# A change to a kernel

A Trainium2 kernel in Tile. Each change is traced through the code before it is run; then its result is given, and at the end why.

## The inputs

From the reference program:

~~~python
D_MODEL = 1024
BATCH = 1
SEQ = 256
DEPTH = 1
CTX_LEN = 256
GRID_W = 64
POOL_WINDOWS = (2, 4, 8, 16)
POOL_GROUPS = len(POOL_WINDOWS)
POOL_GROUP_DIM = 128
POOL_WIDTH = POOL_GROUPS * POOL_GROUP_DIM
GLA_HEADS = 4
GLA_DK = D_MODEL // 2
GLA_DV = D_MODEL
GLA_HK = GLA_DK // GLA_HEADS
GLA_HV = GLA_DV // GLA_HEADS
GLA_GATE_RANK = 16
GLA_GATE_NORMALIZER = 16.0
GLA_CHUNK = 64
N_BRANCHES = 2
IN_WIDTHS = (POOL_WIDTH, GLA_DK, GLA_DK, GLA_DV, GLA_DV, N_BRANCHES * D_MODEL, 2 * GLA_GATE_RANK)
IN_SPLITS = tuple(int(s) for s in np.cumsum(IN_WIDTHS)[:-1])
D_IN = int(sum(IN_WIDTHS))
N_GROUPS = 4
EXPERTS_PER_GROUP = 8
N_EXPERTS = N_GROUPS * EXPERTS_PER_GROUP
TOP_K_IN_GROUP = 2
D_EXPERT = D_MODEL // 2
MOD_CHUNKS = 6
EPS = 1e-6
DEPTH_2 = 2
CHUNK = 64
RMS_EPS = 1e-6
DN_WIDTH = D_MODEL // 2
DN_DHEAD = 128
DN_HEADS = DN_WIDTH // DN_DHEAD
DN_CONV = 4
SA_WIDTH = D_MODEL // 4
SA_DHEAD = 64
SA_HEADS = SA_WIDTH // SA_DHEAD
SA_DKV = SA_DHEAD
IDX_HEADS = 4
def setup_inputs(seed=0):
    out = dict(first_inputs(seed))
    for name, value in second_inputs(seed + 1).items():
        if name != "x":
            out[name + "_2"] = value
    return out
def setup_inputs(seed=0):
    import zlib
    import numpy as np
    out = dict(_drawn_inputs(seed))
    spreads = {}
    factors = {'router_grp_b': 8.0,
     'router_exp_b': 4.342,
     'hg_lb_2': 8.0,
     'hg_norm_2': 10.397,
     'gla_onorm_g': 2.914,
     'dn_norm_2': 5.892,
     'g_ffn_post_2': 3.044}
    for name, (base, spread) in spreads.items():
        noise = np.random.default_rng([zlib.crc32(name.encode()), seed]).standard_normal(out[name].shape)
        drawn = base * np.exp(spread * noise) if base else spread * noise
        out[name] = jnp.asarray(drawn.astype(out[name].dtype))
    for name, factor in factors.items():
        out[name] = (out[name] * factor).astype(out[name].dtype)
    return out
~~~

## The kernel

This version passes the check below. Parts that the changes do not touch are left out, as marked.

~~~python
import contextlib
import itertools
import numpy as _np
import concourse.bass as bass
import concourse.tile as tile
from concourse import mybir
F32 = mybir.dt.float32
F32R = mybir.dt.float32r
BF16 = mybir.dt.bfloat16
I32 = mybir.dt.int32
AF = mybir.ActivationFunctionType
OP = mybir.AluOpType
AX = mybir.AxisListType
P = 128
S = 256
D = 1024
KJ = D // P
EPS = 1e-6
BIG = 3.0e38
N_EXP = 32
CAP = 64
D_FF = 2816
def _consts():
# ... lines 24 to 47 left out
    return names, _np.concatenate([_np.asarray(c[n], _np.float32) for n in names], axis=1)
# ... lines 49 to 53 left out
class K:
    stages = ("b1", "moe", "b2")
    def __init__(self, tc, ins, out, dbg=None):
        self.tc, self.nc, self.i, self.out, self.dbg = tc, tc.nc, ins, out, dbg or {}
# ... lines 58 to 60 left out
    def c(self, name):
        k = _CI[name]
        t, k = ((self.cst, k) if k < N_CONST1 else (self.cstb, k - N_CONST1) if k < N_CONST2
                else (self.cst2, k - N_CONST2))
        return t[:, k * P:(k + 1) * P]
    def wtile(self):
        return self.wst.tile([P, 2048], F32, name="w", tag="w")
# ... lines 68 to 79 left out
    def bk(self, user="dense"):
        return self.bank(next(self.rings[user]))
# ... lines 82 to 85 left out
    def level(self, k, order=None):
        tc = self.tc
        kept = tc.cur_priority
        tc.cur_priority = self.levels.get(k, self.base + 40000 * (order or self.now).index(k))
# ... lines 90 to 92 left out
    def rsq(self, v, scale=1.0, tag=""):
        V, pool = self.nc.vector, self.sml
        n = v.shape[-1]
        k2 = -_np.sign(scale) * (abs(scale) / 2) ** (1 / 3)
# ... lines 97 to 99 left out
        V.tensor_scalar(t.bitcast(I32), v.bitcast(I32), 1, None, op0=OP.logical_shift_right)
        magic = 0x5F3759DF + int(_np.log2(abs(k1)) * 2 ** 23) - 2 ** 31
        V.tensor_scalar(y.bitcast(I32), t.bitcast(I32), -1, magic, op0=OP.mult, op1=OP.add)
        def vy2():
            if n == 1:
                V.tensor_scalar(t, y, y, v, op0=OP.mult, op1=OP.mult)
            else:
                V.tensor_tensor(t, y, y, op=OP.mult)
                V.tensor_tensor(t, t, v, op=OP.mult)
        vy2()
        V.scalar_tensor_tensor(t, t, float(-10 / 3 * k1 ** 2), t, op0=OP.add, op1=OP.mult)
        V.scalar_tensor_tensor(y, t, float(5 * k1 ** 4), y, op0=OP.add, op1=OP.mult)
        vy2()
# ... lines 113 to 119 stand in the diff
        v = self.sml.tile([P, 1], F32, name="pv", tag=f"pv{tag}", bufs=2)
        for n in range(2):
            self.square(x[:, n * 512:(n + 1) * 512], ss[:, n:n + 1])
        self.nc.vector.tensor_scalar(v, ss[:, 0:1], ss[:, 1:2], D * EPS, op0=OP.add, op1=OP.add)
        return v
    normed0, first = None, []
    def diag(self, r, first=None):
        dg = self.sml.tile([P, P], F32, name="dg", tag="dg", bufs=2)
        ins = self.nc.vector.tensor_scalar(dg, self.c("ident"), r, None, op0=OP.mult).ins
        if first in self.hold:
            self.normed0 = ins
        return dg
    hold = (1,)
    def split(self, hi, lo, src):
        self.nc.scalar.copy(hi, src)
        with self.tc.issue_after(self.normed0) if self.normed0 else contextlib.nullcontext():
            self.nc.vector.tensor_sub(lo, src, hi.bitcast(F32))
    def hl(self, shape):
        hi = self.spl.tile([P, 1024], F32R, name="whi", tag="whi")
        lo = self.spl.tile([P, 1024], F32R, name="wlo", tag="wlo")
        n = shape[0] * shape[1]
        return [t[:, :n].rearrange("p (j c) -> p j c", j=shape[0]) for t in (hi, lo)]
    def mm(self, out, l, r, start=True, stop=True):
        return self.nc.tensor.matmul(out, l, r, start=start, stop=stop, skip_group_check=True)
# ... lines 144 to 147 left out
    def dense(self, view, pieces, X, evac, tokens=False, blocks=((0, P), (P, P)), apart=False, slot="w"):
        width = sum(n for _, n in pieces)
        kj = view.shape[1]
        w = self.slot(self.first.pop() if self.first else slot)[:, :kj * width].rearrange("p (j c) -> p j c", j=kj)
# ... lines 152 to 155 left out
        if not isinstance(X, list):
            X = [X]
        accs = [self.bk() for _ in X]
        def mms(a, xh, xl, hi, lo, j0):
            for n in range(2):
                for j in range(4):
                    k = j0 + j
                    first, last = k == 0 and n == 0, k == kj - 1
                    if tokens:
                        ts = slice(n * P, (n + 1) * P)
                        self.mm3(a[:, n * S:n * S + width], xh[:, k, ts], xl[:, k, ts], hi[:, j, :], lo[:, j, :],
                                 first, last)
                    else:
                        s0, m = blocks[n]
                        self.mm3(a[:m, n * S:(n + 1) * S], hi[:, j, s0:s0 + m], lo[:, j, s0:s0 + m],
                                 xh[:, k, :], xl[:, k, :], first, last)
        parts = []
        for j0 in range(0, kj, 4):
            hi, lo = self.hl((4, width))
            self.split(hi, lo, w[:, j0:j0 + 4, :])
            if apart:
                parts.append((hi, lo, j0))
            else:
                for a, (xh, xl) in zip(accs, X):
                    mms(a, xh, xl, hi, lo, j0)
        if apart:
            for a, (xh, xl) in zip(accs, X):
                for p in parts:
                    mms(a, xh, xl, *p)
        evac(*(a.rearrange("p (n t) -> p n t", n=2)[:, :, :width if tokens else S] for a in accs))
    def build(self):
        tc, nc = self.tc, self.nc
        with (tc.tile_pool(name="const", bufs=1) as self.cp,
              tc.tile_pool(name="spl", bufs=2) as self.spl,
              tc.tile_pool(name="sml", bufs=1) as self.sml,
              tc.tile_pool(name="wst", bufs=2) as self.wst,
              tc.tile_pool(name="ps", bufs=1, space=bass.MemoryType.PSUM) as self.psA):
# ... lines 193 to 222 left out
        return self.p8.tile([P, 2048], dt, name=name, tag=tag, bufs=self.n8[tag])
    def block1(self):
        tc = self.tc
        with (tc.tile_pool(name="p8", bufs=1) as self.p8,
              tc.tile_pool(name="b1c", bufs=1) as self.b1p):
            self.ring(dense=(0, 1, 2), h0=(3, 4), h1=(5, 6), la=(3, 4, 5, 6), mod=(7,), out=(3, 4, 5, 6), pre=(0, 1, 2))
            with tc.tile_pool(name="g1", bufs=1) as self.gp:
                oh, ol = self.mixer1()
            with tc.tile_pool(name="mx", bufs=1) as self.mx:
# ... lines 232 to 235 left out
    def mod_tile(self, ci, j, ps, w, sm_):
        wv = self.i["w_mod"][0].rearrange("(p j) c -> p j c", j=KJ)
# ... lines 238 to 241 left out
        ps = self.bk("pre")
# ... lines 243 to 249 left out
        V = self.nc.vector
# ... lines 251 to 262 left out
    def mixer1(self):
        nc, i, gp, bp = self.nc, self.i, self.gp, self.b1p
        V = nc.vector
# ... lines 266 to 268 left out
        with L("start"):
# ... lines 270 to 283 left out
            wv = i["w_in"][0].rearrange("(p j) c -> p j c", j=KJ)
# ... lines 285 to 332 left out
            A, B = T("A", (2, KJ)), T("B", (2, KJ))
# ... lines 334 to 340 left out
            CX = []
# ... lines 342 to 357 left out
                nc.tensor.transpose(ps[:, :16], rows, self.c("ident")[:16, :16])
                V.tensor_copy(col, ps[:, :16])
        C, X = CX
# ... lines 361 to 405 left out
        yh, yl = (T(n, (4, S), F32R) for n in ("yh", "yl"))
        pw = T("pw", (4, P))
# ... lines 408 to 430 left out
        self.g2b = bp.tile([P, D], F32, name="g2b")
        AB2 = bp.tile([P, 2, KJ], F32, name="AB2")
        self.A2, self.B2 = AB2[:, 0, :], AB2[:, 1, :]
# ... lines 434 to 453 left out
            self.mod_tile(ci, j, md["ps"], self.wtile(), sm_)
# ... lines 455 to 475 left out
        with L("end"):
            oh, ol = (h3(self.t8(n, "V", F32R)) for n in ("oh", "ol"))
# ... lines 478 to 490 left out
    def mixer1_out(self, oh, ol):
        nc, i = self.nc, self.i
        V = nc.vector
        h3 = lambda t: t.rearrange("p (j t) -> p j t", t=S)
        gates = self.gates
        with self.level("end", self.order1):
# ... lines 497 to 509 left out
            wv = i["w_o"][0].rearrange("(j p) c -> p j c", p=P)
            ys = [[self.bk("out") for n in range(2)] for t in range(2)]
            def mm(t, k, hi, lo):
                ts = slice(t * P, (t + 1) * P)
                for n in range(2):
                    cs = slice(n * 512, (n + 1) * 512)
                    self.last_mm = self.mm3(ys[t][n], mh[:, k, ts], ml[:, k, ts], hi[:, 0, cs], lo[:, 0, cs], k == 0, k == KJ - 1).ins
# ... lines 517 to 531 left out
            for t in range(2):
# ... lines 533 to 535 left out
                for n in range(2):
                    cs = slice(n * 512, (n + 1) * 512)
# ... lines 538 to 541 left out
        V = nc.vector
        ps = self.bk("la")
# ... lines 544 to 546 left out
        nc.scalar.activation(tmp, ps, AF.Abs, bias=b)
        V.tensor_scalar(la, ps, b, 0.0, op0=OP.add, op1=OP.min)
# ... lines 549 to 551 left out
        V.tensor_tensor(la, la, tmp, op=OP.subtract)
        G["la"][h, d] = la
    def gla_head(self, h, G):
        nc, T = self.nc, G["T"]
        V = nc.vector
        bk = lambda: self.bk(f"h{h % 2}")
# ... lines 558 to 561 left out
        for d in range(2):
# ... lines 563 to 566 left out
            last = c3(p[:, S:])[:, :, 63:64]
# ... lines 568 to 574 left out
            else:
                V.tensor_tensor(rem, p, la, op=OP.subtract)
                cum = p[:, :S]
                V.tensor_tensor(c3(cum), lb, c3(rem[:, S:]), op=OP.subtract)
            qe, ke = T("qe", (S,), tag="qk", bufs=8), T("ke", (S,), tag="qk", bufs=8)
            nc.scalar.activation(rem, rem, AF.Exp, scale=1.0 / 16)
            V.tensor_tensor(rem, rem, kh.rearrange("p w t -> p (w t)"), op=OP.mult)
            nc.scalar.activation(qe, cum, AF.Exp, scale=1.0 / 16)
            V.tensor_tensor(qe, qe, qh, op=OP.mult)
            nc.scalar.activation(ke, cum, AF.Exp, scale=-1.0 / 16)
            V.tensor_tensor(ke, ke, kh[:, 1, :], op=OP.mult)
            qd.append(qe)
            ki.append(ke)
            ps = bk()
            for t in range(4):
                nc.tensor.transpose(ps[:, t * P:(t + 1) * P], rem[:, t * P:(t + 1) * P], self.c("ident"))
            kr = T("krN", (512,), bufs=3)
            nc.scalar.copy(kr, ps)
# ... lines 593 to 596 left out
            nc.scalar.copy(s, ps[:, :S])
            order = (0, 1, 2, 3) if d == 0 else (3, 2, 1, 0)
            for n in order:
                st[d][n] = s
                if n == order[-1]:
                    break
                ps = bk()
                r = slice(64 * (n % 2), 64 * (n % 2) + 64)
# ... lines 605 to 609 left out
        for d in range(2):
            ps = bk()
            for t in range(2):
                ts = slice(t * P, (t + 1) * P)
# ... lines 614 to 617 left out
            V.copy_predicated(w(s), self.c(("tri", "trit")[d]).bitcast(I32)[:, None, :].to_broadcast([P, 2, P]),
                              w(ps[:, :S]))
            sc.append(s)
        V.tensor_tensor(sc[0], sc[0], sc[1], op=OP.add)
        ps = bk()
        for t in range(2):
            o = ps[:, t * S:(t + 1) * S]
            self.mm(o, sc[0][:, t * P:(t + 1) * P], vx[:, t, hs], True, False)
            for n in (2 * t, 2 * t + 1):
                r = slice(64 * (n % 2), 64 * (n % 2) + 64)
# ... lines 628 to 634 left out
        for t in range(2):
            V.scalar_tensor_tensor(sg[:, t, hs], ps[:, t * S:(t + 1) * S], y[:, t:t + 1], sg[:, t, hs],
                                   op0=OP.mult, op1=OP.mult)
    ahead = "SKmmmmmmVVCCXXwwx"
    ending = "SKmmmmmmVVCCXXSKmmmmmmV"
    n_mw = 6
    def mw(self, tag):
        return self.mx.tile([P, 2048], F32, name="mw", tag="mw", bufs=self.n_mw)
    def moe_setup(self):
        nc, i, mx = self.nc, self.i, self.mx
# ... lines 645 to 652 stand in the diff
                        self.wparts.append([wv[k][e0 + q, :, :, c * 256:(c + 1) * 256] for q in range(2)])
                else:
                    for j0 in (0, nj):
                        for q in range(2):
                            self.wparts.append([wv[k][e0 + q, :, j0:j0 + nj, :]])
        self.wparts.insert(-4, None)
        self.wready, self.wnext = [], 0
        full = len(self.wparts) // len(self.ahead) - 1
        self.wtags = itertools.chain(self.ahead * full, self.ending)
        self.vec2_load(mx)
        self.xh, self.xl = (mx.tile([P, 2, D], F32R, name=n) for n in ("xnh", "xnl"))
    def router(self):
        V = self.nc.vector
        ps = self.bk("pre")
        for j in range(KJ):
            self.mm(ps[:, :36], self.B2[:, j:j + 1].to_broadcast([P, P]), self.rw[:, j, :], j == 0, j == KJ - 1)
        V.tensor_tensor(self.rb, ps[:, :36], self.rb, op=OP.add)
        V.tensor_tensor(self.rw, self.rw, self.A2[:, :, None].to_broadcast([P, KJ, 36]), op=OP.mult)
    def wfetch(self, n=1, after=None):
        for _ in range(n):
            if self.wnext < len(self.wparts):
                src = self.wparts[self.wnext]
                self.wnext += 1
                w = self.slot(next(self.wtags))
                if src is None:
                    self.rows = w.rearrange("p (k c) -> p k c", k=2)
                    for k, r in enumerate((self.i["final_norm_g"][None, :], self.i["g_mix_pre_2"][0:1, :])):
                        self.load(self.rows[:, k, :], r.to_broadcast([P, D]))
                    self.nc.vector.tensor_tensor(self.rows[:, 1, :], self.rows[:, 0, :], self.rows[:, 1, :], op=OP.mult)
                    continue
                w = w.rearrange("p (q j c) -> p q j c", q=len(src), j=src[0].shape[1])
                with self.tc.issue_after(after) if after else contextlib.nullcontext():
                    for q, v in enumerate(src):
                        self.load(w[:, q], v)
                self.wready.append(w[:, 0] if len(src) == 1 else w)
    def moe(self):
        tc, nc, mx = self.tc, self.nc, self.mx
        self.phase()
        self.ring(pre=(0, 1, 2, 7), acc=(3, 4, 5, 6))
        self.wfetch(len(self.ahead) - 1 - self.wnext, self.last_load)
        xh, xl = self.xh, self.xl
        cw = mx.tile([P, 2, N_EXP], F32, name="cw")
        pos = mx.tile([P, 2, N_EXP], F32, name="pos")
        ovw = mx.tile([P, 2, N_EXP], F32, name="ovw")
        cnt = mx.tile([1, 1], I32, name="cnt")
        ohs = self.route(xh, xl, cw, pos, ovw, cnt)
        self.wfetch(1)
        self.experts(xh, xl, cw, pos, ovw, cnt, ohs)
        self.finish()
    def route(self, xh, xl, cw, pos, ovw, cnt):
        tc, nc, mx = self.tc, self.nc, self.mx
        V = nc.vector
        def tl(name, *shape):
            return mx.tile([P, *shape], F32, name=name, tag=name, bufs=2)
        sel = mx.tile([P, 2, N_EXP], F32, name="sel")
        late = []
        xTs = mx.tile([P, KJ, S], F32, name="xT", tag="xg")
        self.iota1 = mx.tile([P, CAP], F32, name="iota1")
        V.tensor_scalar(self.iota1, self.c("iota")[:, :CAP], 1.0, None, op0=OP.add)
        self.accs = [[self.bk("acc") for n in range(2)] for t in range(2)]
        rs, pl = [], []
        for t in range(2):
            x = self.x[:, t, :]
            xT = xTs[:, :, t * P:(t + 1) * P]
            rs.append(self.rsq(self.sums(x, "r"), D ** 0.5, "r"))
            for j0 in (0, 4):
                ps = self.bk("pre")
                with tc.issue_after(self.last_mm):
                    for j in range(4):
                        nc.tensor.transpose(ps[:, j * P:(j + 1) * P], x.rearrange("p (f j) -> p j f", j=KJ)[:, j0 + j, :],
                                            self.c("ident"))
                nc.scalar.copy(xT[:, j0:j0 + 4, :], ps.rearrange("p (j t) -> p j t", j=4))
            ps = self.bk("pre")
            pl.append(ps)
            for j in range(KJ):
                self.mm(ps[:, :36], xT[:, j, :], self.rw[:, j, :], j == 0, j == KJ - 1)
            with tc.issue_after(self.last_mm):
                for n in range(2):
                    self.mm(self.accs[t][n], self.c("ident"), x[:, n * 512:(n + 1) * 512], True, False)
        for t in range(2):
            r, ps = rs[t], pl[t]
            with tc.issue_after(self.x_done) if not t else contextlib.nullcontext():
# ... lines 735 to 737 left out
                gt, gr, mk, em, top, mr = (tl(n, w) for n, w in (("gt", 8), ("gr", 8), ("mk", 4), ("em", N_EXP), ("top", 8),
                                                                 ("mr", N_EXP)))
# ... lines 740 to 745 left out
                V.tensor_tensor(em.rearrange("p (g e) -> p g e", g=4), lg[:, 8:].rearrange("p (g e) -> p g e", g=4),
                                mk[:, :, None].to_broadcast([P, 4, 8]), op=OP.add)
                V.max(top, em)
                V.memset(top[:, 2:], BIG)
                V.match_replace(mr, top, em, -BIG)
                V.tensor_scalar(sel[:, t, :], mr, -0.5 * BIG, None, op0=OP.is_lt)
                ps = self.bk("pre")
                if t:
                    self.mm(ps[:, :N_EXP], self.c("ones"), sel[:, 0, :], True, False)
                self.mm(ps[:, :N_EXP], self.c("sfull"), sel[:, t, :], t == 0, True)
                V.scalar_tensor_tensor(pos[:, t, :], ps[:, :N_EXP], 1.0, sel[:, t, :], op0=OP.add, op1=OP.mult)
                late.append((lg, gt, gm, em, top))
# ... lines 758 to 766 stand in the diff
        ps = self.bk("pre")
        self.mm(ps[:1, :1], oc, self.c("ones")[:, :1])
        V.tensor_copy(cnt, ps[:1, :1])
        for t in range(2):
            lg, gt, gm, em, top = late[t]
            V.tensor_scalar(gm, gt[:, 0:1], -1.0, None, op0=OP.mult)
            ge, gs, es, tm = (tl(n, w) for n, w in (("ge", 4), ("gs", 1), ("es", 1), ("tm", 1)))
            nc.scalar.activation(ge, lg[:, :4], AF.Exp, bias=gm, accum_out=gs)
            V.tensor_scalar(tm, top[:, 0:1], -1.0, None, op0=OP.mult)
            nc.scalar.activation(em, em, AF.Exp, bias=tm)
# ... lines 777 to 779 left out
            V.tensor_scalar(cw[:, t, :], em, es, None, op0=OP.mult)
        V.tensor_tensor(ovw, over, cw, op=OP.mult)
        self.dump("cw", cw)
        self.dump("posm", pos)
        return ohs
    def one_hot(self, g, t, pos):
        o = self.mx.tile([P, S], F32R, name="oh", tag="oh", bufs=2)
        self.last_oh = self.nc.vector.tensor_tensor(
            o.rearrange("p (e s) -> p e s", e=4), self.iota1[:, None, :].to_broadcast([P, 4, CAP]),
            pos[:, t, 4 * g:4 * g + 4, None].to_broadcast([P, 4, CAP]), op=OP.is_equal).ins
        return o
    def spill(self, cnt, *a):
        n = self.nc.values_load(cnt[0:1, 0:1], min_val=0, max_val=2 * S)
        with self.tc.If(n > 0):
            self.overflow(*a)
    def overflow(self, xh, xl, ovw):
        tc, nc, i = self.tc, self.nc, self.i
        V = nc.vector
        f4 = lambda tag: self.spl.tile([P, 1024], F32R, name=tag, tag=tag).bitcast(F32)
        tl = lambda name, w: self.mx.tile([P, w], F32, name=name)
        hT = self.mx.tile([P, KJ, S], F32, name="hT", tag="xg")
        for j in range(KJ):
# ... lines 802 to 808 stand in the diff
        V.memset(cnt, 0.0)
        with tc.For_i(0, N_EXP, 1) as e:
            for t in range(2):
                V.scalar_tensor_tensor(m, self.c("iota")[:, :N_EXP], cnt, ovw[:, t, :],
                                       op0=OP.is_equal, op1=OP.mult, accum_out=col[:, t:t + 1])
            hid = f4("wlo").rearrange("p (f t) -> p f t", f=4)
            for f in range(4):
                ps = self.bk("pre")
                for k, n in enumerate(("moe_w1", "moe_w3")):
                    v = i[n][0].rearrange("e (p j) c -> e p j c", j=KJ)
                    w = f4("whi").rearrange("p (j c) -> p j c", j=KJ)
                    self.load(w, v[bass.ds(e, 1), :, :, f * P:(f + 1) * P].rearrange("e p j c -> (e p) j c"))
                    for j in range(KJ):
                        self.mm(ps[:, k * S:(k + 1) * S], w[:, j, :], hT[:, j, :], j == 0, j == KJ - 1)
                nc.scalar.activation(hid[:, f, :], ps[:, :S], AF.Silu)
                V.tensor_tensor(hid[:, f, :], hid[:, f, :], ps[:, S:], op=OP.mult)
            v = i["moe_w2"][0].rearrange("e (f p) c -> e p f c", p=P)
            for n in range(2):
                cs = slice(n * 512, (n + 1) * 512)
                pss = [self.bk("pre") for _ in range(2)]
                for f in range(0, 4, 2):
                    w = f4("whi").rearrange("p (f c) -> p f c", f=2)
                    self.load(w, v[bass.ds(e, 1), :, f:f + 2, cs].rearrange("e p f c -> (e p) f c"))
                    for t in range(2):
                        for q in range(2):
                            self.mm(pss[t], hid[:, f + q, t * P:(t + 1) * P], w[:, q, :], f + q == 0, f + q == 3)
                for t in range(2):
                    o = f4("whi")[:, :512]
                    V.scalar_tensor_tensor(o, pss[t], col[:, t:t + 1], self.g2b[:, cs], op0=OP.mult, op1=OP.mult)
# ... lines 838 to 938 stand in the diff
            col = lambda k: [self.sml.tile([P, 2], F32, name=k, tag=k, bufs=2) for _ in range(2)]
            self.s1, self.s2 = col("ps1"), col("ps2")
        for t in range(2):
            self.nc.vector.tensor_tensor(self.x[:, t, cs], self.accs[t][n], self.rows[:, 1, cs], op=OP.mult)
        for t in range(2):
            self.square(self.accs[t][n], self.s1[t][:, n:n + 1])
    def finish(self):
        nc = self.nc
        self.tail = []
        for t in range(2):
            for j0 in (0, 4):
                ps = self.bank((0, 1, 2, 7)[2 * t + j0 // 4])
                for j in range(4):
                    nc.tensor.transpose(ps[:, j * P:(j + 1) * P],
                                        self.x[:, t, :].rearrange("p (f j) -> p j f", j=KJ)[:, j0 + j, :], self.c("ident"))
                self.tail.append((t, j0, ps))
        for t in range(2):
            for n in range(2):
                cs = slice(n * 512, (n + 1) * 512)
                nc.vector.tensor_tensor(self.x[:, t, cs], self.accs[t][n], self.rows[:, 0, cs], op=OP.mult)
                self.square(self.x[:, t, cs], self.s2[t][:, n:n + 1])
    def tail_factors(self, t):
        V = self.nc.vector
        a, b = self.s1[t], self.s2[t]
        V.tensor_scalar(a[:, 0:1], a[:, 0:1], a[:, 1:2], D * EPS, op0=OP.add, op1=OP.add)
        V.tensor_scalar(b[:, 0:1], b[:, 0:1], b[:, 1:2], None, op0=OP.add)
        V.scalar_tensor_tensor(b[:, 0:1], a[:, 0:1], EPS, b[:, 0:1], op0=OP.mult, op1=OP.add)
        return self.rsq(b[:, 0:1], D ** 0.5, "s")
    def scale_x(self):
        for t in range(2):
            r = self.rsq(self.s1[t][:, 0:1], D ** 0.5, "r")
            for n in range(2):
                cs = slice(n * 512, (n + 1) * 512)
                with self.tc.issue_after(self.normed0) if self.normed0 else contextlib.nullcontext():
                    self.nc.vector.tensor_scalar(self.x[:, t, cs], self.x[:, t, cs], r, None, op0=OP.mult)
    order = ("gates v1 z1 v0 chunks cq q1 hg q0 bq cf inv out z0 sp1 rest sp0 k0 ci qi k1 cg").split()
    emit = ("k0 k1 qi bq sp0 ci inv v1 v0 q1 q0 rest cq z0 z1 chunks cg sp1 hg").split()
    banks = dict(dense=(0, 1), delta=(2, 3, 4), hgrn=(5, 6), sparse=(7,), out=(0, 1, 6, 7), pre=(2, 3))
    plain, lates = 1, (5, 6)
    order2, emit2 = order, emit
    def vec2_load(self, tp):
        i, gq = self.i, self.nc.gpsimd.dma_start
        self.rows2 = []
        for l in range(2):
# ... lines 983 to 993 left out
            gq(al0[:, :4], i["dn_a_log_2"][l:l + 1, :].to_broadcast([P, 4]))
            gq(al0[:, 4:], i["dn_dt_bias_2"][l:l + 1, :].to_broadcast([P, 4]))
            self.rows2.append((rows, fr, al0))
    def vec2(self):
        nc, i, vp = self.nc, self.i, self.v2p
        self.v2 = []
        for l in range(2):
            v = {}
            rows, fr, al0 = self.rows2[l]
            ps = self.bk("pre")
            nc.tensor.transpose(ps[:, :54], rows, self.c("ident")[:54, :54])
            for q in range(2):
                nc.tensor.transpose(ps[:, 64 + 66 * q:130 + 66 * q], fr[q], self.c("ident")[:66, :66])
            col = vp.tile([P, 54], F32, name=f"col{l}")
            nc.scalar.copy(col, ps[:, :54])
# ... lines 1009 to 1018 left out
            if l == 0:
                e = vp.tile([P, 2, 2], F32, name="lbe")
                m = vp.tile([P, 2], F32, name="lbm")
                hl = col[:, 50:54].rearrange("p (l n) -> p l n", l=2)
# ... lines 1023 to 1038 left out
    def post_norm(self, t, ys, g):
        V = self.nc.vector
# ... lines 1041 to 1048 left out
        for n in range(2):
            cs = slice(n * 512, (n + 1) * 512)
            V.scalar_tensor_tensor(self.x[:, t, cs], pg[:, cs], r, self.x[:, t, cs], op0=OP.mult, op1=OP.add)
    def pre_norm(self, t, g, hu):
        xg = self.tmp("xg")
        for n in range(2):
            cs = slice(n * 512, (n + 1) * 512)
            self.nc.vector.tensor_tensor(xg[:, cs], self.x[:, t, cs], g[:, cs], op=OP.mult)
        self.norm_T(t, xg, hu)
    def norm_T(self, t, xg, hu):
        nc = self.nc
        xj = xg.rearrange("p (f j) -> p j f", j=KJ)
        for j0 in (0, 4):
            ps = self.bk("pre")
            for j in range(4):
                nc.tensor.transpose(ps[:, j * P:(j + 1) * P], xj[:, j0 + j, :], self.c("ident"))
# ... lines 1065 to 1068 left out
        nc, V = self.nc, self.nc.vector
        ts = slice(t * P, (t + 1) * P)
        ps = self.bk("pre")
        self.mm(ps[:, :P], self.c("ones"), self.diag(r, t))
        nc.scalar.copy(rb[:, ts], ps[:, :P])
        os = self.spl.tile([P, 1024], F32R, name="whi", tag="whi").bitcast(F32).rearrange("p (j t) -> p j t", j=KJ)
        for j0 in (0, 4):
# ... lines 1076 to 1085 left out
    def dense32(self, w, view, pieces, X, evac, blocks=((0, P), (P, P))):
        width = sum(n for _, n in pieces)
# ... lines 1088 to 1114 left out
                with tc.tile_pool(name="pre", bufs=1) as pp:
# ... lines 1116 to 1166 left out
    def down(self, view, order, dh, dl, post, l, pre, ln, late_):
        order = list(order)
        g = self.row(post, l)
        gn = self.row(pre, ln) if ln < 2 else None
        ys = [[self.bk("out") for n in range(2)] for t in range(2)]
        def mm(t, k, hi, lo):
            ts = slice(t * P, (t + 1) * P)
            for n in range(2):
                cs = slice(n * 512, (n + 1) * 512)
                self.mm3(ys[t][n], dh[:, k, ts], dl[:, k, ts], hi[:, 0, cs], lo[:, 0, cs],
                         k == order[0], k == order[-1])
# ... lines 1178 to 1208 left out
    def conv(self, out, ps, taps, raw=None):
# ... lines 1210 to 1219 left out
    def mixer(self, l, mp, hh, hl, hu, rb):
        nc, v = self.nc, self.v2[l]
        V = nc.vector
# ... lines 1223 to 1228 left out
        X = (hh, hl)
        other = "AB"[self.side == "A"]
        wv = self.i["w_in_2"][l].rearrange("(p j) c -> p j c", j=KJ)
        ident = self.c("ident")
# ... lines 1233 to 1277 left out
        oh, ol = (self.big(n, other) for n in ("oh", "ol"))
# ... lines 1279 to 1315 left out
        nc, V = self.nc, self.nc.vector
# ... lines 1317 to 1324 left out
        nc.scalar.activation(gb, gb, AF.Ln, bias=1.0)
        V.scalar_tensor_tensor(ga, ga, 0.0, gb, op0=OP.max, op1=OP.add)
        V.scalar_tensor_tensor(ga, ga, -1.0, v["a"][:, None, :].to_broadcast([P, 2, 4]), op0=OP.mult, op1=OP.mult)
        nc.scalar.activation(bt, baN[:, :, :4], AF.Exp, scale=-1.0)
        V.tensor_scalar(bt, bt, 1.0, None, op0=OP.add)
        V.reciprocal(bt, bt)
        ps = self.bk("delta")
# ... lines 1332 to 1359 left out
        ps = self.bk("delta")
# ... lines 1361 to 1365 left out
    def delta_inverse(self, T, kT, gt):
        nc, V = self.nc, self.nc.vector
        ident = self.c("ident")
        hv = lambda a: a.rearrange("p (h c) -> p h c", h=4)
        E = gt["E"]
        ps = self.sumsq(T, kT)
# ... lines 1372 to 1422 left out
    def delta_rest(self, T, qkv, gt, dn):
        nc, V = self.nc, self.nc.vector
        ident = self.c("ident")
# ... lines 1426 to 1430 left out
        rs = self.rsq(dn["ss"], 0.5)
# ... lines 1432 to 1454 left out
        ps = self.sumsq(T, qT)
# ... lines 1456 to 1475 left out
        V = nc.vector
# ... lines 1477 to 1515 left out
    def delta_out(self, t, T, v, o_, sz, oh, ol):
        nc, V = self.nc, self.nc.vector
        ss = T("doss", (4,), bufs=2)
        for h in range(4):
            scr = T("dscr", (P,), BF16, bufs=2)
# ... lines 1521 to 1526 left out
        ps = self.bk("delta")
        for h in range(4):
            nc.tensor.transpose(ps[:, h * P:(h + 1) * P], o_[:, t, h, :], self.c("ident"))
# ... lines 1530 to 1534 left out
    def sparse(self, t, T, bq, kk2, vN, qi, ki2, wi, oh, ol):
        nc = self.nc
        V = nc.vector
# ... lines 1538 to 1557 left out
        for _ in range(8):
# ... lines 1559 to 1563 left out
        mx, sm_ = T("mx", (4, 1), bufs=2), T("smx", (4, 1), bufs=2)
        V.tensor_reduce(mx, rl, axis=AX.X, op=OP.max, negate=True)
# ... lines 1566 to 1571 left out
        for kt in range(t + 1):
            ps = self.bk("sparse")
            for h in range(4):
                nc.tensor.transpose(ps[:, h * P:(h + 1) * P], rl[:, h, kt * P:(kt + 1) * P], self.c("ident"))
            PT = T("PT", (4, P), bufs=2)
# ... lines 1577 to 1586 left out
    def hgrn_gates(self, T, v, cf):
        nc, V = self.nc, self.nc.vector
        fl = lambda a: a.rearrange("p n t -> p (n t)")
        kk, B = T("hk", (2, S)), T("hB", (2, S))
        with self.tc.issue_after(self.table):
            nc.scalar.activation(cf, cf, AF.Exp, scale=-1.0)
        nc.scalar.activation(cf, cf, AF.Ln, bias=1.0)
        nc.scalar.activation(cf, cf, AF.Exp, scale=-1.0)
# ... lines 1595 to 1598 left out
        V.tensor_tensor_scan(fl(B), self.m1, fl(cf), 0.0, op0=OP.mult, op1=OP.add)
        return kk, B
    def hgrn(self, T, v, hg, cq, sg, ci, oh, ol):
        nc = self.nc
        V = nc.vector
        fl = lambda a: a.rearrange("p n t -> p (n t)")
        ck = lambda a: a.rearrange("p n (c t) -> p n c t", t=64)
        kk, B = hg
        h2 = lambda name: T(name, (2, S), tag="h2", bufs=6)
        A = [T(f"hA{t}", (4, P)) for t in range(2)]
        for t in range(2):
            nc.gpsimd.memset(A[t], 0.0)
        last = ck(B)[:, :, :, 63:64]
# ... lines 1612 to 1643 left out
        V.tensor_tensor(ck(ke), last.to_broadcast([P, 2, 4, 64]), ck(B), op=OP.subtract)
# ... lines 1645 to 1647 left out
        V.tensor_tensor(qs, qs, cq, op=OP.mult)
# ... lines 1649 to 1674 left out
        ps = self.bk("hgrn")
# ... lines 1676 to 1683 left out
        ps = self.bk("hgrn")
# ... lines 1685 to 1695 left out
def _build(tc, ins, out, dbg=None):
# ... lines 1697 to 1712 left out
~~~

## The check

Each version is built for the chip and then run in the instruction-level simulator with its race detector on. The run must end, and the outputs must be finite and agree with the reference within bounds. A version can fail by a data race, a semaphore race, a deadlock, NaN or inf, wrong values, a read of memory that it has not written, or a refusal by the build. The simulator fills memory that was never written with NaN and refuses most reads of bytes that still belong to an earlier tile. Tile gives a tile its slot at its first write; tiles of one tag take their slots in the order in which the code first writes them, while other ready work may be reordered; a deadlock over slots is found when the kernel is built. The race detector takes semaphore waits and drains, with what follows from them, as order. Queue order serves between TensorE's matmuls and transposes, except in the row-tile case below; on another engine it does not order a compute instruction's write after an earlier compute instruction's read, whatever the distance. It also counts as data races, when nothing orders them, two engines on one PSUM bank and 32-partition quadrant, reads included; two matmuls from different row tiles of one tiling mode into one bank and quadrant; and two Pool instructions in which different Q7 cores both read or both write the same 16 partitions, the cores being counted from each operand's start partition. A wait on an engine's compute instruction covers its earlier compute instructions. Most reads of SBUF or PSUM bytes last written under another tensor's name are refused, padding included.

## Change 1, to the kernel above

~~~diff
--- before.py
+++ after.py
@@ -113,7 +113,7 @@
         V.scalar_tensor_tensor(y, t, float(-3 * k2 ** 2), y, op0=OP.add, op1=OP.mult)
         return y
     def square(self, x, out):
-        scr = self.sml.tile([P, 512], BF16, name="pscr", tag="pscr", bufs=2)
+        scr = self.sml.tile([P, 512], BF16, name="pscr", tag="pscr", bufs=1)
         self.nc.scalar.activation(scr[:, :x.shape[-1]], x, AF.Square, accum_out=out)
     def sums(self, x, tag):
         ss = self.sml.tile([P, 2], F32, name="pss", tag=f"pss{tag}", bufs=2)
@@ -645,8 +645,11 @@
         V = nc.vector
         wv = {k: i[f"moe_{k}"][0].rearrange("e (p j) c -> e p j c", p=P) for k in ("w1", "w3", "w2")}
         self.wparts = []
-        for e0 in range(0, N_EXP, 2):
+        for n in range(N_EXP // 2 + 1):
             for k in ("w1", "w3", "w2"):
+                e0 = 2 * n if k != "w2" else 2 * n - 2
+                if not 0 <= e0 < N_EXP:
+                    continue
                 nj = 4 if k != "w2" else 2
                 if k == "w2" and e0 == N_EXP - 2:
                     for c in range(4):
@@ -758,9 +761,14 @@
         ohs = [self.one_hot(0, t, pos) for t in range(2)]
         for t in range(2):
             x = self.x[:, t, :]
-            nc.scalar.mul(xh[:, t, :], x, rs[t])
-            with tc.issue_after(self.last_oh if t else self.x_done):
-                V.scalar_tensor_tensor(xl[:, t, :], x, rs[t], xh[:, t, :].bitcast(F32), op0=OP.mult, op1=OP.subtract)
+            xj, hj, lj = (x.rearrange("p (f j) -> p j f", j=KJ),
+                          *(a[:, t, :].rearrange("p (j f) -> p j f", j=KJ) for a in (xh, xl)))
+            for j0 in (0, 4):
+                js = slice(j0, j0 + 4)
+                nc.scalar.mul(hj[:, js, :], xj[:, js, :], rs[t])
+                with tc.issue_after(self.last_oh if t else self.x_done):
+                    V.scalar_tensor_tensor(lj[:, js, :], xj[:, js, :], rs[t], hj[:, js, :].bitcast(F32),
+                                           op0=OP.mult, op1=OP.subtract)
         over, oc = mx.tile([P, 2, N_EXP], F32, name="over"), tl("oc", 1)
         V.tensor_scalar(over, pos, float(CAP + 1), None, op0=OP.is_ge)
         V.tensor_reduce(oc, over, axis=AX.XY, op=OP.add)
@@ -802,7 +810,7 @@
             ps = self.bk("pre")
             for t in range(2):
                 for x in (xh, xl):
-                    self.mm(ps[:, t * P:(t + 1) * P], x[:, t, :].rearrange("p (f j) -> p j f", j=KJ)[:, j, :].bitcast(F32),
+                    self.mm(ps[:, t * P:(t + 1) * P], x[:, t, j * P:(j + 1) * P].bitcast(F32),
                             self.c("ident"), x is xh, x is xl)
             V.tensor_scalar(hT[:, j, :], ps[:, :S], self.A2[:, j:j + 1], self.B2[:, j:j + 1], op0=OP.mult, op1=OP.add)
         cnt, col, m = tl("e", 1), tl("ocol", 2), tl("om", N_EXP)
@@ -838,101 +846,124 @@
                     self.mm(self.accs[t][n], self.c("ident"), o, False, False)
             V.tensor_scalar(cnt, cnt, 1.0, None, op0=OP.add)
     def experts(self, xh, xl, cw, pos, ovw, cnt, oh):
-        tc, nc, mx = self.tc, self.nc, self.mx
-        V = nc.vector
-        A, B = self.A2, self.B2
-        accs = self.accs
-        for g in range(8):
-            if g:
-                oh = [self.one_hot(g, t, pos) for t in range(2)]
-            xg = mx.tile([P, KJ, S], F32, name="xg", tag="xg")
-            for j0 in range(0, KJ, 2):
-                ps = self.bk("pre")
-                for j in range(2):
-                    k = 0
-                    for x in (xh, xl):
-                        for t in range(2):
-                            self.mm(ps[:, j * S:(j + 1) * S], x[:, t, :].rearrange("p (f j) -> p j f", j=KJ)[:, j0 + j, :], oh[t],
-                                    k == 0, k == 3)
-                            k += 1
-                V.tensor_scalar(xg[:, j0, :], ps[:, :S], A[:, j0:j0 + 1], B[:, j0:j0 + 1], op0=OP.mult, op1=OP.add)
-                nc.scalar.activation(xg[:, j0 + 1, :], ps[:, S:], AF.Identity, scale=A[:, j0 + 1:j0 + 2],
-                                     bias=B[:, j0 + 1:j0 + 2])
-            for pr in range(2):
-                e0 = 4 * g + 2 * pr
-                h = []
-                for _ in range(2):
-                    ps = self.bk("pre")
-                    for j0 in (0, 4):
-                        ws = [self.wready.pop(0) for q in range(2)]
-                        for j in range(4):
-                            for q in range(2):
-                                s = (2 * pr + q) * 64
-                                self.mm(ps[64 * q:64 * q + 64, :], xg[:, j0 + j, s:s + 64], ws[q][:, j, :],
-                                        j0 + j == 0, j0 + j == KJ - 1)
-                        self.wfetch(2)
-                    h.append(ps)
-                sh = self.spl.tile([P, 1024], F32R, name="whi", tag="whi").bitcast(F32)
-                hid, PT = sh[:, :512], mx.tile([P, S], F32R, name="PT", tag="PT", bufs=2)
-                self.silu = nc.scalar.activation(hid, h[0], AF.Silu).ins
-                V.tensor_tensor(hid, hid, h[1], op=OP.mult)
-                ps = self.bk("pre")
-                ssl = slice(pr * P, (pr + 1) * P)
-                for t in range(2):
-                    nc.tensor.transpose(ps[:, t * P:(t + 1) * P], oh[t].bitcast(F32)[:, ssl], self.c("ident"))
-                for t in range(2):
-                    self.mm(ps[:, S:S + 2], oh[t].bitcast(F32)[:, ssl], cw[:, t, e0:e0 + 2], t == 0, t == 1)
-                nc.scalar.copy(PT, ps[:, :S])
-                pw = mx.tile([P, 1], F32, name="pw", tag="pw", bufs=2)
-                for q in range(2):
-                    r = slice(64 * q, 64 * q + 64)
-                    V.tensor_copy(pw[r, :], ps[r, S + q:S + q + 1])
-                ps = self.bk("pre")
-                for j in range(4):
-                    nc.tensor.transpose(ps[:, j * P:(j + 1) * P], hid.rearrange("s (p j) -> s j p", j=4)[:, j, :],
-                                        self.c("ident"))
-                hT = sh[:, 512:].rearrange("p (j s) -> p j s", j=4)
-                nc.scalar.copy(hT, ps.rearrange("p (j s) -> p j s", j=4))
-                last = e0 == N_EXP - 2
-                width = 256 if last else 512
-                ys = [self.bk("pre") for _ in range(D // width)]
-                yh, yl = self.hl((1, D))
-                def w2(c, j, q, w):
-                    self.mm(ys[c][64 * q:64 * q + 64, :width], hT[:, j, 64 * q:64 * q + 64], w, j == 0, j == 3)
-                def add(c):
-                    cs = slice(c * width, (c + 1) * width)
-                    n, o = divmod(c * width, 512)
-                    yg = sh[:, o if last else n * 512:][:, :width]
-                    V.scalar_tensor_tensor(yg, ys[c][:, :width], pw, self.g2b[:, cs], op0=OP.mult, op1=OP.mult)
-                    self.split(yh[:, 0, cs], yl[:, 0, cs], yg)
-                    for t in range(2):
-                        for y in (yh, yl):
-                            self.mm(accs[t][n][:, o:o + width], PT[:, t * P:(t + 1) * P], y[:, 0, cs], False,
-                                    last and y is yl)
-                if last:
-                    for c in range(4):
-                        w = self.wready.pop(0)
-                        for j in range(4):
-                            for q in range(2):
-                                w2(c, j, q, w[:, q, j, :])
-                        add(c)
-                        if c % 2:
-                            self.gains(c // 2)
-                    continue
-                for h_ in range(2):
-                    ws = [self.wready.pop(0) for q in range(2)]
-                    for n in range(2):
-                        for j in range(2):
-                            for q in range(2):
-                                w2(n, 2 * h_ + j, q, ws[q][:, j, n * 512:(n + 1) * 512])
-                    self.wfetch(2)
-                for n in range(2):
-                    add(n)
-            if g == 1:
+        tc = self.tc
+        n = N_EXP // 2
+        pair, before = None, None
+        for k in range(n + 1):
+            if k < n:
+                g, pr = divmod(k, 2)
+                if not pr:
+                    if g:
+                        oh = [self.one_hot(g, t, pos) for t in range(2)]
+                    xg = self.gather(xh, xl, oh)
+                pair = self.up(pr, xg, [self.weighted(k, t, oh[t], cw) for t in range(2)])
+            if before:
+                if k == n:
+                    self.down_last(*before)
+                else:
+                    ys = self.down2(*before)
+            if k < n:
+                self.turn(*pair)
+            if before and k < n:
+                for c in range(2):
+                    self.add(c, 512, ys[c], *before)
+            before = pair
+            if k == 4:
                 with tc.issue_after(self.silu):
                     self.vec2()
-            if g == 3:
+            if k == 8:
                 self.spill(cnt, xh, xl, ovw)
+    def weighted(self, k, t, oh, cw):
+        o = self.mx.tile([P, P], F32, name="ohw", tag="ohw", bufs=2)
+        two = lambda a: a.rearrange("p (e s) -> p e s", e=2)
+        self.nc.vector.tensor_tensor(two(o), two(oh[:, (k % 2) * P:(k % 2 + 1) * P].bitcast(F32)),
+                                     cw[:, t, 2 * k:2 * k + 2, None].to_broadcast([P, 2, CAP]), op=OP.mult)
+        return o
+    def gather(self, xh, xl, oh):
+        nc, V = self.nc, self.nc.vector
+        A, B = self.A2, self.B2
+        xg = self.mx.tile([P, KJ, S], F32, name="xg", tag="xg")
+        for j0 in range(0, KJ, 2):
+            ps = self.bk("pre")
+            for j in range(2):
+                k = 0
+                for x in (xh, xl):
+                    for t in range(2):
+                        self.mm(ps[:, j * S:(j + 1) * S], x[:, t, (j0 + j) * P:(j0 + j + 1) * P], oh[t], k == 0, k == 3)
+                        k += 1
+            V.tensor_scalar(xg[:, j0, :], ps[:, :S], A[:, j0:j0 + 1], B[:, j0:j0 + 1], op0=OP.mult, op1=OP.add)
+            nc.scalar.activation(xg[:, j0 + 1, :], ps[:, S:], AF.Identity, scale=A[:, j0 + 1:j0 + 2],
+                                 bias=B[:, j0 + 1:j0 + 2])
+        return xg
+    def up(self, pr, xg, ohw):
+        nc, V, mx = self.nc, self.nc.vector, self.mx
+        h = []
+        for _ in range(2):
+            ps = self.bk("pre")
+            for j0 in (0, 4):
+                ws = [self.wready.pop(0) for q in range(2)]
+                for j in range(4):
+                    for q in range(2):
+                        s = (2 * pr + q) * 64
+                        self.mm(ps[64 * q:64 * q + 64, :], xg[:, j0 + j, s:s + 64], ws[q][:, j, :],
+                                j0 + j == 0, j0 + j == KJ - 1)
+                self.wfetch(2)
+            h.append(ps)
+        sh = self.spl.tile([P, 1024], F32R, name="whi", tag="whi").bitcast(F32)
+        hid = sh[:, :512]
+        self.silu = nc.scalar.activation(hid, h[0], AF.Silu).ins
+        V.tensor_tensor(hid, hid, h[1], op=OP.mult)
+        PT = mx.tile([P, S], F32R, name="PT", tag="PT", bufs=2)
+        pw = mx.tile([P, 1], F32, name="pw", tag="pw", bufs=2)
+        return sh, PT, pw, ohw
+    def turn(self, sh, PT, pw, ohw):
+        nc, V = self.nc, self.nc.vector
+        ps = self.bk("pre")
+        for j in range(4):
+            nc.tensor.transpose(ps[:, j * P:(j + 1) * P], sh[:, :512].rearrange("s (p j) -> s j p", j=4)[:, j, :],
+                                self.c("ident"))
+        nc.scalar.copy(sh[:, 512:].rearrange("p (j s) -> p j s", j=4), ps.rearrange("p (j s) -> p j s", j=4))
+        ps = self.bk("pre")
+        for t in range(2):
+            nc.tensor.transpose(ps[:, t * P:(t + 1) * P], ohw[t], self.c("ident"))
+        V.tensor_scalar(PT, ps[:, :S], 0.0, None, op0=OP.is_gt)
+        V.tensor_reduce(pw, ps[:, :S], axis=AX.X, op=OP.add)
+    def w2(self, ps, hT, j, q, w):
+        self.mm(ps[64 * q:64 * q + 64, :w.shape[-1]], hT[:, j, 64 * q:64 * q + 64], w, j == 0, j == 3)
+    def down2(self, sh, PT, pw, ohw):
+        hT = sh[:, 512:].rearrange("p (j s) -> p j s", j=4)
+        ys = [self.bk("pre") for _ in range(2)]
+        ws = [self.wready.pop(0) for _ in range(4)]
+        for n in range(2):
+            for j in range(4):
+                for q in range(2):
+                    self.w2(ys[n], hT, j, q, ws[2 * (j // 2) + q][:, j % 2, n * 512:(n + 1) * 512])
+        self.wfetch(4)
+        return ys
+    def add(self, c, width, ps, sh, PT, pw, ohw, last=False):
+        cs = slice(c * width, (c + 1) * width)
+        n, o = divmod(c * width, 512)
+        yg = sh[:, o if last else n * 512:][:, :width]
+        self.nc.vector.scalar_tensor_tensor(yg, ps[:, :width], pw, self.g2b[:, cs], op0=OP.mult, op1=OP.mult)
+        if c == 0:
+            self.yhl = [self.spl.tile([P, 1024], F32R, name="wlo", tag="wlo") for _ in range(2)]
+        yh, yl = (a[:, cs] for a in self.yhl)
+        self.split(yh, yl, yg)
+        for t in range(2):
+            for y in (yh, yl):
+                self.mm(self.accs[t][n][:, o:o + width], PT[:, t * P:(t + 1) * P], y, False, last and y is yl)
+    def down_last(self, *pair):
+        sh = pair[0]
+        hT = sh[:, 512:].rearrange("p (j s) -> p j s", j=4)
+        for c in range(4):
+            ps = self.bk("pre")
+            w = self.wready.pop(0)
+            for j in range(4):
+                for q in range(2):
+                    self.w2(ps, hT, j, q, w[:, q, j, :])
+            self.add(c, 256, ps, *pair, last=True)
+            if c % 2:
+                self.gains(c // 2)
     def gains(self, n):
         cs = slice(n * 512, (n + 1) * 512)
         if n == 0:
~~~

### Trace

1. Hunks in order.
- `square`: tag `pscr` goes from 2 slots to 1.
- `moe_setup`: `wparts` is reordered, each pair's w2 now following the next pair's w1 and w3. This touches `wtags` and the `insert(-4, None)` entry.
- `route`: `xh`, `xl` are written permuted as "(j f)", in two halves.
- `overflow`: reads `x[:, t, j*P:(j+1)*P]`.
- `experts`: split into `gather`, `up`, `down2`, `turn`, `add`, `down_last`, pipelined by one pair. New tag `ohw` (bufs 2); `yhl` takes two `wlo` tiles; `PT` and `pw` come from `ohw`. The `pre` ring (0, 1, 2, 7) is drawn in a new order; `vec2` moves to k=4, `spill` to k=8.

2. `pscr`. Only ScalarE activations write it and nothing reads it. Each tile is released after its single write, so one slot only serialises the squares. SBUF: `pscr` frees 1024 B per partition, `ohw` adds 2×512 B; growth is about zero.

3. Layout. `hj[p,j,f]` is `xh[j*128+f]` and receives `x[f*8+j]*r`. The old readers took "(f j)" at j, the same elements. `gather` and `overflow` both read the slice `j*P:(j+1)*P`, so feature f*8+j still meets `A2[:, j]` and the weight view "(p j)". Halves j0=0 and 4 cover all 1024 columns before `gather` or `overflow` reads them.

4. Weight order. n=0 gives w1, w3 of e0=0 (8 parts); n=1..15 give w1, w3 of 2n, then w2 of 2n−2; n=16 gives only w2 of e0=30 in four column parts. Total 16×8 + 15×4 + 4 = 192, plus `None` = 193; `full` = 193//17 − 1 = 10, tags 170 + 23 = 193, matching. Pops: k=0 `up` 8; k=1..15 `up` 8 then `down2` 4; k=16 four. Same sequence. In `down2`, parts are (j0=0,q0), (0,q1), (2,q0), (2,q1); `ws[2*(j//2)+q][:, j%2]` is row j of expert q.

5. Weight slots. 17 parts are fetched ahead, and part i+17 takes the tag of part i. `up` pops 2, issues matmuls, fetches 2. `down2` pops 4, issues all matmuls, then `wfetch(4)`, so each reuse is traced after the last reader. Part 187 ends w2 of pair 14, 188 is `None` (ending position 18, an `m`), and 189 to 192 are fetched by `up(15)`, whose eight fetches are 185 to 192. `None` adds nothing to `wready`, which holds 184–187 and 189–192 afterwards, eight parts for eight pops. `rows` is live at the end with at most three later `m` parts, within `n_mw = 6`. The body of `slot` is left out.

6. Banks, with ring position s. Odd k: `h` takes s, s+1; `ys` takes s+2, s+3; `turn` takes s, s+1 again. `h[0]` and `h[1]` have been read by Silu and the multiply inside `up`, and `ys` stays untouched until `add`. Even k: `gather` takes four banks first, each evacuated at once, after `add` of the previous trip has read `ys`. Does `vec2` (k=4) or `overflow` (k=8) overwrite a live bank? Both follow `add`, and `turn` has emptied its banks into `sh`, `PT`, `pw`. At k=16 each `ps` is read by `add` directly. No live bank is drawn again.

7. Written-bits. `down2` issues `start` at j=0 for q=0 on partitions 0–63 and q=1 on 64–127. The Trainium skill, "PSUM — Partial Sum Buffer", states that a first matmul clears bits only over the quadrants it writes, so the two groups are independent. All contractions in the new methods use 128 partitions, so there are no differing row tiles among them. `accs` never gets `start` again.

8. Tag `whi`, 2 slots. Trip k holds sh(k−1) until `add` and sh(k), first written by Silu. sh(k) needs sh(k−2), released by `add` in trip k−1. `yh` no longer comes from `whi`, so two slots suffice. In `add`, c=0 writes `yg` to sh[:, :512] (old `hid`, already transposed in `turn`); c=1 overwrites `hT` after all `down2` matmuls. In `down_last`, o alternates 0, 256, 0, 256, inside the first 512 columns, so `hT` survives all four c.

9. Does `spill` at k=8 deadlock? sh(8) stays live across the `If`, since `down2` reads it at k=9. `overflow` therefore has one `whi` slot. Each `w = f4("whi")` is loaded, read by its matmuls and dead before the next; each `o` is read by one matmul into `accs`. `pss` needs the two `w` in turn, never together. One slot carries that chain. `hid` on `wlo`: both `yhl` tiles die in `add` at k=8. `hT` on tag `xg` (1 slot): at k=8 `gather` has just written `xg` for g=4, and `up(1, xg, …)` at k=9 still reads it.

10. Following that: `if not pr:` makes `xg` at k=8 (g=4, pr=0); k=9 has pr=1 and reuses it. Between them `overflow` runs `hT = self.mx.tile([P, KJ, S], F32, name="hT", tag="xg")`. `gather` allocates `xg` with `tag="xg"` and no `bufs`; `hT` and `xTs` likewise, so the pool's default holds. The `mx` pool is opened with `bufs=1` in `block1`, and `self.mx` is what `moe` uses. In the old code `spill` came at `g == 3` after both pairs, with `xg` dead; the equivalent point is the end of k=7.
The first write of `hT` waits for the release of `xg`(g=4), which waits for the k=9 matmuls. The `If` is scheduled as one unit. Could k=9's `up` move ahead of it? The matmuls of `up(9)` write `pre` banks that `overflow` writes earlier in the trace, so they are ordered after the block. The block waits for the slot, the slot waits for `up(9)`, `up(9)` waits for the block. The cycle exists at build whatever `cnt` holds.

11. Remaining places. `weighted`: `oh` is read as F32, `cw` is complete from `route`; the two `ohw` tiles are read in `turn` of the same trip, and `oh` is dead before the next `one_hot`. `PT` is first written in `turn(k)` while PT(k−1) awaits `add`: two slots, and PT(k−2) is gone. Transposed `ohw` has at most one nonzero per slot row, so `is_gt 0` gives the one-hot and the sum gives the weight; a weight that underflows to 0 contributes 0 either way. Both reads have one PSUM input on VectorE. `split` and the old `route` already produce F32R on VectorE; the builder's rule for `is_gt` into F32R is not among the printed lines, and the Trainium skill does not say. The reduce output is F32.

12. Weighing. Layout, weight order, banks and values close. The one fault is the single `xg` slot claimed by `hT` inside the `If` at k=8 while `xg` of group 4 is still needed at k=9. It holds on every schedule and is met at build, before any simulation. The forecast is a slot deadlock reported when the kernel is built.

Verdict before the run: it deadlocks (chance of passing: 6 in 100).

### Result

The version deadlocked.

~~~text
DeadlockException: Deadlock detected!
Tile ohw_5271 (needed by I-5272, InstTensorTensor from kernel.py::879) is waiting for a slot of tag 'ohw' (without tag= or offset=, a tile's tag is its name) of pool 'mx' (bufs=2); all of that tag's slots are held by ohw_5110, ohw_5112.
Tile oh_5493 (needed by I-5494, InstTensorTensor from kernel.py::795) is waiting for a slot of tag 'oh' (without tag= or offset=, a tile's tag is its name) of pool 'mx' (bufs=2); all of that tag's slots are held by oh_5222, oh_5224.
Tile hT_4909 (needed by I-4908, BassTileConditionalBlock from kernel.py::801) is waiting for a slot of tag 'xg' of pool 'mx' (bufs=1); all of that tag's slots are held by xg_4738.
Tile mw_5123 (needed by I-5124, InstDMACopy from kernel.py::75) is waiting for a slot of tag 'mw' (without tag= or offset=, a tile's tag is its name) of pool 'mx' (bufs=6); all of that tag's slots are held by mw_4674, mw_4699, mw_4701, mw_4703, mw_4705, mw_4796.
Tile w8_5160 (needed by I-5161, InstDMACopy from kernel.py::75) is waiting for a slot of tag 'V' of pool 'p8' (bufs=2); all of that tag's slots are held by w8_4798, w8_4808.
Tile w8_5187 (needed by I-5188, InstDMACopy from kernel.py::75) is waiting for a slot of tag 'C' of pool 'p8' (bufs=2); all of that tag's slots are held by w8_4810, w8_4821.
Tile w8_5191 (needed by I-5192, InstDMACopy from kernel.py::75) is waiting for a slot of tag 'X' of pool 'p8' (bufs=2); all of that tag's slots are held by w8_4823, w8_4833.
Tile w_5284 (needed by I-5285, InstDMACopy from kernel.py::75) is waiting for a slot of tag 'w' (without tag= or offset=, a tile's tag is its name) of pool 'wst' (bufs=2); all of that tag's slots are held by w_4835, w_4860.
Tile w8_5297 (needed by I-5298, InstDMACopy from kernel.py::75) is waiting for a slot of tag 'S' of pool 'p8' (bufs=1); all of that tag's slots are held by w8_4863.
[cut]
~~~

## Trying a fix

Step 10 found this fault: `hT_4909`, wanted by conditional block I-4908, waits for tag `xg` (`bufs=1`), held by `xg_4738`. The other printed waits queue behind it; the list is cut. Spilling at k=7, after the last read of that group's `xg`, frees the slot.

~~~diff
--- before.py
+++ after.py
@@ -872,5 +872,5 @@
                 with tc.issue_after(self.silu):
                     self.vec2()
-            if k == 8:
+            if k == 7:
                 self.spill(cnt, xh, xl, ovw)
     def weighted(self, k, t, oh, cw):
~~~

At the end of k=7, `up(7)` has made the last read of group 3's `xg`, and group 4's `gather` follows the block. The `wlo` pair has died in `add`, and no `pre` bank is live. `sh(7)` still holds one of two `whi` slots, so the loop in `overflow` must run through one. That, and any fault that the deadlock hid, such as the unproven F32R output of `is_gt`, are the risks. Chance of passing: 80 in 100.

The patched version deadlocked.

~~~text
DeadlockException: Deadlock detected!
Tile oh_5222 (needed by I-5223, InstTensorTensor from kernel.py::795) is waiting for a slot of tag 'oh' (without tag= or offset=, a tile's tag is its name) of pool 'mx' (bufs=2); all of that tag's slots are held by oh_4950, oh_4952.
Tile ohw_5110 (needed by I-5111, InstTensorTensor from kernel.py::879) is waiting for a slot of tag 'ohw' (without tag= or offset=, a tile's tag is its name) of pool 'mx' (bufs=2); all of that tag's slots are held by ohw_4999, ohw_5001.
Tile whi_4818 (needed by I-4748, BassTileConditionalBlock from kernel.py::801) is waiting for a slot of tag 'whi' (without tag= or offset=, a tile's tag is its name) of pool 'spl' (bufs=2); only 1 of that tag's slots is held (by whi_4676), but this control-flow block can't start until as many are free as its body uses.
[cut]
~~~

### A second try, on top of the first

The wait for `xg` is absent from the new message, which is cut; the first patch fell short because a second wait showed. Block I-4748 needs as many free `whi` slots as its body uses, two, while `whi_4676` holds one. At k=7 that is `sh`: `turn` has filled it and `down2` reads it at k=8, after the block. One slot would carry the chain, but the block reserves its count before it starts. The cause is the change's pipeline, which carries `sh` past `spill`. The `oh` and `ohw` waits queue behind. The body can avoid `whi`. Tag `wlo` has two slots of equal shape, both free once `add` has consumed `yhl`: `hid` takes one, and the successive `w` and `o` tiles share the other.

~~~diff
--- before.py
+++ after.py
@@ -825,5 +825,5 @@
                 for k, n in enumerate(("moe_w1", "moe_w3")):
                     v = i[n][0].rearrange("e (p j) c -> e p j c", j=KJ)
-                    w = f4("whi").rearrange("p (j c) -> p j c", j=KJ)
+                    w = f4("wlo").rearrange("p (j c) -> p j c", j=KJ)
                     self.load(w, v[bass.ds(e, 1), :, :, f * P:(f + 1) * P].rearrange("e p j c -> (e p) j c"))
                     for j in range(KJ):
@@ -836,5 +836,5 @@
                 pss = [self.bk("pre") for _ in range(2)]
                 for f in range(0, 4, 2):
-                    w = f4("whi").rearrange("p (f c) -> p f c", f=2)
+                    w = f4("wlo").rearrange("p (f c) -> p f c", f=2)
                     self.load(w, v[bass.ds(e, 1), :, f:f + 2, cs].rearrange("e p f c -> (e p) f c"))
                     for t in range(2):
@@ -842,5 +842,5 @@
                             self.mm(pss[t], hid[:, f + q, t * P:(t + 1) * P], w[:, q, :], f + q == 0, f + q == 3)
                 for t in range(2):
-                    o = f4("whi")[:, :512]
+                    o = f4("wlo")[:, :512]
                     V.scalar_tensor_tensor(o, pss[t], col[:, t:t + 1], self.g2b[:, cs], op0=OP.mult, op1=OP.mult)
                     self.mm(self.accs[t][n], self.c("ident"), o, False, False)
~~~

The block now uses no `whi` slot, so `sh(7)` can stay live across it. Its two `wlo` slots are free after `add` at k=7, and the next `yhl` comes after the block. Inside, `hid` and one `w` or `o` fill both slots, and each `w` and `o` dies before the next must be written. No space is added. Faults hidden behind the build error, such as the F32R output of `is_gt`, remain the main risk. Chance of passing: 80 in 100.

The patched version passed the check.

The run confirms that the block builds and that no further fault stops the check; the patched version was not run on a chip. The patch cures the fault for the check: the pipeline stays, and `overflow` no longer competes with the live `sh`. It gives up an overlap: while `hid` is live, `w` and `o` take turns in one `wlo` slot. The run does not show whether `cnt` made the `If` body execute.

## Why change 1 failed

Two rules decide. A tile keeps its slot until its last reader is done, so a conditional block cannot claim a one-slot tag from a tile whose last read is ordered after it. When a body's tiles of a tag are all first written in it, as those of `whi` are here, the block also starts only when as many slots of that tag are free as its body uses; that a shorter chain could run through fewer does not help.

The change breaks the first rule by its `spill` index, which falls between the two trips that share an `xg`. It breaks the second by its pipeline, which holds the pair's `sh` over the end of every trip that has a `down2` still to come.

The kernel before the change called `spill` at `g == 3`, after both pairs had read `xg` and after each pair had finished with its own `sh`. Moving the call alone restores only the first protection.

On a chip. The build stops while the instructions are being ordered, so no program exists and nothing reaches a chip.

The trace in hindsight. Step 10 decided the first fault. Its "equivalent point", the end of k=7, is equivalent for `xg` only, so step 12's "The one fault" is false. Step 9's "One slot carries that chain" is no ground for safety: the block waits for its full count of slots, as the first try's run showed. For the same reason step 8's "two slots suffice" is true of the trips alone and false once the block claims `whi` too.

Step 5 is false on the last fetches, without effect on the verdict. With 17 parts fetched ahead and one fetch per pop, `up(14)` fetches 181 to 188 and `down2` at k=14 fetches 189 to 192; `up(15)` fetches nothing. The rule that part i+17 takes the tag of part i ends at part 184, an `S` in `ending` where part 167 is a `w`, and 184 is fetched before part 170, the previous `S`, has been read.

Step 10's edge from `up(9)` to the block through the `pre` banks was inferred; no message names it. Step 5 rested on the left-out body of `slot`. Step 11's doubt on `is_gt` into F32R is settled for the check, since the patched version keeps that line and passes.

To carry over. When a loop that holds a conditional block is re-indexed or pipelined, whether or not the block moves, list for each tag that its body uses the tiles that the body does not use, that are written before the block and whose last read is ordered after it, add the slots that the body uses, and compare the sum with the tag's `bufs`.
